# A change to a kernel

A Trainium2 kernel in Tile. Each change is traced through the code before it is run; then its result is given, and at the end why.

## The inputs

From the reference program:

~~~python
D_MODEL = 1024
BATCH = 1
SEQ = 256
DEPTH = 2
N_A_LAYERS = DEPTH // 2
N_B_LAYERS = DEPTH - N_A_LAYERS
D_FF = 2816
MACARON_WEIGHT = 0.5
D_RNN = D_MODEL
LRU_HEADS = 4
LRU_BLOCK = D_RNN // LRU_HEADS
CONV_WIDTH = 4
LRU_C = 8.0
N_HEADS = 8
HEAD_DIM = D_MODEL // N_HEADS
MOBA_BLOCK = 256
MOBA_TOPK = 3
Q_CHUNK = 16
N_BUCKETS = 32
MAX_DISTANCE = 128
RMS_EPS = 1e-6
kernel_name = "yoco_rglru_moba_macaron"
_drawn_inputs = setup_inputs
def setup_inputs(seed: int = 0) -> dict:
    key = jax.random.key(seed)
    ks = iter(jax.random.split(key, 64))
    def nrm(shape, scale):
        return jax.random.normal(next(ks), shape, jnp.float32) * scale
    def gain(shape):
        return 1.0 + nrm(shape, 0.05)
    d, f = D_MODEL, D_FF
    u = jax.random.uniform(next(ks), (N_A_LAYERS, D_RNN), jnp.float32, 0.9, 0.999)
    return {
        "x": nrm((BATCH, SEQ, d), 1.0),
        "ffn1_pre_g": gain((DEPTH, d)),
        "ffn1_post_g": gain((DEPTH, d)),
        "ffn1_w_gate": nrm((DEPTH, d, f), d ** -0.5),
        "ffn1_w_up": nrm((DEPTH, d, f), d ** -0.5),
        "ffn1_w_down": nrm((DEPTH, f, d), f ** -0.5),
        "ffn2_pre_g": gain((DEPTH, d)),
        "ffn2_post_g": gain((DEPTH, d)),
        "ffn2_w_gate": nrm((DEPTH, d, f), d ** -0.5),
        "ffn2_w_up": nrm((DEPTH, d, f), d ** -0.5),
        "ffn2_w_down": nrm((DEPTH, f, d), f ** -0.5),
        "mix_pre_g": gain((DEPTH, d)),
        "mix_post_g": gain((DEPTH, d)),
        "lru_w_in": nrm((N_A_LAYERS, d, 2 * D_RNN), d ** -0.5),
        "lru_b_in": nrm((N_A_LAYERS, 2 * D_RNN), 0.02),
        "lru_conv_w": nrm((N_A_LAYERS, CONV_WIDTH, D_RNN), CONV_WIDTH ** -0.5),
        "lru_conv_b": nrm((N_A_LAYERS, D_RNN), 0.02),
        "lru_w_r": nrm((N_A_LAYERS, LRU_HEADS, LRU_BLOCK, LRU_BLOCK), LRU_BLOCK ** -0.5),
        "lru_b_r": nrm((N_A_LAYERS, D_RNN), 0.02),
        "lru_w_i": nrm((N_A_LAYERS, LRU_HEADS, LRU_BLOCK, LRU_BLOCK), LRU_BLOCK ** -0.5),
        "lru_b_i": nrm((N_A_LAYERS, D_RNN), 0.02),
        "lru_lambda": jnp.log(u / (1.0 - u)),
        "lru_w_out": nrm((N_A_LAYERS, D_RNN, d), D_RNN ** -0.5),
        "lru_b_out": nrm((N_A_LAYERS, d), 0.02),
        "kv_norm_g": gain((d,)),
        "w_kv": nrm((d, 2 * N_HEADS * HEAD_DIM), d ** -0.5),
        "attn_w_q": nrm((N_B_LAYERS, d, N_HEADS * HEAD_DIM), d ** -0.5),
        "attn_w_o": nrm((N_B_LAYERS, N_HEADS * HEAD_DIM, d), (N_HEADS * HEAD_DIM) ** -0.5),
        "rel_bias": nrm((N_HEADS, N_BUCKETS), 0.5),
    }
def setup_inputs(seed=0):
    import zlib
    import numpy as np
    out = dict(_drawn_inputs(seed))
    spreads = {}
    factors = {'lru_b_r': 8.0, 'lru_b_i': 8.0}
    for name, (base, spread) in spreads.items():
        noise = np.random.default_rng([zlib.crc32(name.encode()), seed]).standard_normal(out[name].shape)
        drawn = base * np.exp(spread * noise) if base else spread * noise
        out[name] = __import__('jax').numpy.asarray(drawn.astype(out[name].dtype))
    for name, factor in factors.items():
        out[name] = (out[name] * factor).astype(out[name].dtype)
    return out
~~~

## The kernel

This version passes the check below.

~~~python
import math
from contextlib import ExitStack
import concourse.bass as bass
import concourse.tile as tile
from concourse import mybir
from concourse.masks import make_identity
from concourse._compat import with_exitstack
F32 = mybir.dt.float32
F32R = mybir.dt.float32r
BF16 = mybir.dt.bfloat16
AF = mybir.ActivationFunctionType
ALU = mybir.AluOpType
AX = mybir.AxisListType
P = 128
D = 1024
S = 256
NT = S // P
KD = D // P
FF = 2816
FC = 256
NFC = FF // FC
NH = 8
HD = 128
NB = 32
CW = 4
EPS = 1e-6
LRU_C = 8.0
WB = 512
NEG = -1.0e30
AHEAD = 4
WBUFS = 5
RBUFS = 3
KB1 = 12
KB2 = 8
class Prog:
    def __init__(self):
        self.steps = []
    def add(self, fn, *pieces):
        self.steps.append((fn, pieces))
    def run(self, prepare, ahead):
        order, seen = [], set()
        for _, pieces in self.steps:
            for p in pieces:
                if p not in seen:
                    seen.add(p)
                    order.append(p)
        at = {p: n for n, p in enumerate(order)}
        done = 0
        used = -1
        for fn, pieces in self.steps:
            for p in pieces:
                used = max(used, at[p])
            while done < len(order) and done <= used + ahead:
                prepare(order[done])
                done += 1
            fn()
@with_exitstack
def trunk_kernel(ctx, tc, t, out):
    nc = tc.nc
    cp = ctx.enter_context(tc.tile_pool(name="cp", bufs=1))
    wp = ctx.enter_context(tc.tile_pool(name="wp", bufs=WBUFS))
    ws = ctx.enter_context(tc.tile_pool(name="ws", bufs=2))
    ps = ctx.enter_context(tc.tile_pool(name="ps", bufs=2, space=bass.MemoryType.PSUM))
    prog = Prog()
    uid = [0]
    def nm(s):
        uid[0] += 1
        return f"{s}_{uid[0]}"
    def big(dtype=F32, shape=(P, D)):
        return ws.tile(list(shape), dtype, tag="big", name=nm("big"), bufs=11)
    def kb1(dtype=F32):
        return ws.tile([P, S], dtype, tag="kb1", name=nm("kb1"), bufs=KB1)
    def acc(tt):
        return ps.tile([P, D], F32, tag=f"acc{tt}", name=nm("acc"), bufs=1)
    def bank():
        return ps.tile([P, 512], F32, tag="bank", name=nm("bank"), bufs=2)
    def trb():
        return ps.tile([P, 512], F32, tag="trb", name=nm("trb"), bufs=2)
    def small(w=1):
        return ws.tile([P, w], F32, tag=f"small{w}", name=nm("small"), bufs=12)
    x0 = t["x"].rearrange("b s d -> (b s) d")
    x = []
    for tt in range(NT):
        xt = cp.tile([P, D], F32, tag=f"x{tt}", name=f"x{tt}")
        nc.sync.dma_start(xt, x0[tt * P:(tt + 1) * P, :])
        x.append(xt)
    ident = cp.tile([P, P], F32, tag="ident", name="ident")
    make_identity(nc, ident)
    mhalf = cp.tile([P, 1], F32, tag="mhalf", name="mhalf")
    nc.gpsimd.memset(mhalf, -0.5)
    rows = cp.tile([P, P], F32, tag="rows", name="rows")
    nc.vector.memset(rows, 0.0)
    lrow = cp.tile([P, P], F32, tag="lrow", name="lrow")
    nc.vector.memset(lrow, 0.0)
    col_of = {}
    at = 0
    for name, n in (("ffn1_pre_g", 16), ("mix_pre_g", 16), ("ffn2_pre_g", 16), ("kv_norm_g", 8),
                    ("lru_b_in", 16), ("lru_conv_w", 32), ("lru_conv_b", 8), ("lru_b_r", 8),
                    ("lru_b_i", 8)):
        a = t[name]
        if len(a.shape) == 1:
            src = a.rearrange("(k p) -> k p", p=P)
        elif len(a.shape) == 2:
            src = a.rearrange("l (k p) -> (l k) p", p=P)
        else:
            src = a.rearrange("l w (k p) -> (l w k) p", p=P)
        nc.scalar.dma_start(rows[at:at + n, :], src)
        col_of[name] = at
        at += n
    nc.scalar.dma_start(lrow[:KD, :], t["lru_lambda"].rearrange("l (k p) -> (l k) p", p=P))
    cols = cp.tile([P, 2, P], F32, tag="cols", name="cols")
    pc = trb()
    nc.tensor.transpose(pc[:, 0:P], rows, ident)
    nc.tensor.transpose(pc[:, P:2 * P], lrow, ident)
    nc.vector.tensor_copy(cols, pc[:, 0:2 * P].rearrange("p (a b) -> p a b", b=P))
    def col(name, i, n=1):
        c = col_of[name] + i
        return cols[:, 0, c:c + n]
    lam = cols[:, 1, 0:KD]
    sp = cp.tile([P, 6, KD], F32, tag="sp", name="sp")
    spp, spn = sp[:, 4, :], sp[:, 5, :]
    def lru_consts():
        e, z, z2, pl = sp[:, 0, :], sp[:, 1, :], sp[:, 2, :], sp[:, 3, :]
        nc.scalar.activation(e, lam, AF.Abs)
        nc.scalar.activation(e, e, AF.Exp, scale=-1.0)
        nc.vector.tensor_scalar(z, e, 2.0, None, op0=ALU.add)
        nc.vector.reciprocal(z, z)
        nc.vector.tensor_mul(z, e, z)
        nc.vector.tensor_mul(z2, z, z)
        nc.vector.memset(pl, 2.0 / 17.0)
        for c in (15, 13, 11, 9, 7, 5, 3, 1):
            nc.vector.tensor_mul(pl, pl, z2)
            nc.vector.tensor_scalar(pl, pl, 2.0 / c, None, op0=ALU.add)
        nc.vector.tensor_mul(pl, pl, z)
        nc.vector.tensor_scalar(z, lam, -1.0, 0.0, op0=ALU.mult, op1=ALU.max)
        nc.vector.tensor_add(pl, pl, z)
        nc.vector.tensor_scalar(spp, pl, LRU_C, None, op0=ALU.mult)
        nc.vector.tensor_scalar(spn, pl, -LRU_C, None, op0=ALU.mult)
    pieces = {}
    def prepare(key):
        kind = key[0]
        raw = wp.tile([P, 2048], F32, tag="raw", name=nm("raw"), bufs=RBUFS)
        if kind == "gu":
            _, gate, up, l, c, kh = key
            v = raw.rearrange("p (k g f) -> p k g f", k=4, g=2)
            for g, name in ((0, gate), (1, up)):
                src = t[name][l, kh * 512:(kh + 1) * 512, c * FC:(c + 1) * FC]
                nc.sync.dma_start(v[:, :, g, :], src.rearrange("(k p) f -> p k f", p=P))
        elif kind == "rows":
            _, name, l, k2 = key
            src = t[name][l, k2 * 256:(k2 + 1) * 256, :]
            nc.sync.dma_start(raw.rearrange("p (k f) -> p k f", k=2),
                              src.rearrange("(k p) f -> p k f", p=P))
        elif kind == "cols":
            _, name, l, c, kh = key
            a = t[name] if l is None else t[name][l]
            src = a[kh * 512:(kh + 1) * 512, c * WB:(c + 1) * WB]
            nc.sync.dma_start(raw.rearrange("p (k f) -> p k f", k=4),
                              src.rearrange("(k p) f -> p k f", p=P))
        else:
            _, name, l = key
            nc.sync.dma_start(raw.rearrange("p (k f) -> p k f", k=8),
                              t[name][l].rearrange("h (k p) j -> p (h k) j", p=P))
        hi = wp.tile([P, 2048], F32R, tag="whi", name=nm("whi"))
        lo = wp.tile([P, 2048], F32R, tag="wlo", name=nm("wlo"))
        nc.scalar.activation(hi, raw, AF.Copy)
        nc.vector.tensor_sub(lo, raw, hi.bitcast(F32))
        pieces[key] = (hi, lo)
    def mm3(o, a, b, start, stop):
        nc.tensor.matmul(o, a[0], b[0], start=start, stop=False)
        nc.tensor.matmul(o, a[0], b[1], start=False, stop=False)
        nc.tensor.matmul(o, a[1], b[0], start=False, stop=stop)
    def split(hi, lo, src):
        nc.scalar.activation(hi, src, AF.Copy)
        nc.vector.tensor_sub(lo, src, hi.bitcast(F32))
    def rstd_of(src, half):
        junk = ws.tile([P, D], BF16, tag="kb2", name=nm("junk"), bufs=KB2)
        ss, m, r = small(), small(), small()
        nc.scalar.activation(junk, src, AF.Square, accum_out=ss)
        f = 4.0 if half else 1.0
        nc.gpsimd.tensor_scalar(m, ss, f / D, f * EPS, op0=ALU.mult, op1=ALU.add)
        nc.gpsimd.tensor_tensor(r, m, mhalf, op=ALU.pow)
        return r
    def gain(name, l):
        g = ws.tile([P, D], F32, tag="gain", name=nm("gain"), bufs=2)
        a = t[name][l:l + 1, :]
        nc.sync.dma_start(g, a.broadcast_to([P, D]))
        return g
    def post(tt, src, g, half, split_out=None):
        r = rstd_of(src, half)
        for h in range(2):
            sl = slice(h * 512, (h + 1) * 512)
            y = ws.tile([P, 512], F32, tag="kb2", name=nm("y"), bufs=KB2)
            nc.vector.scalar_tensor_tensor(y, src[:, sl], r, g[:, sl], op0=ALU.mult, op1=ALU.mult)
            nc.vector.tensor_add(x[tt][:, sl], x[tt][:, sl], y)
            if split_out is not None:
                nc.sync.dma_start(split_out[:, sl], x[tt][:, sl])
    def pre(tt, name, i):
        hi, lo = big(F32R), big(F32R)
        for h in range(2):
            pt = trb()
            for k in range(4):
                kk = 4 * h + k
                nc.tensor.transpose(pt[:, k * P:(k + 1) * P], x[tt][:, kk * P:(kk + 1) * P], ident)
            xg = ws.tile([P, 512], F32, tag="kb2", name=nm("xg"), bufs=KB2)
            nc.vector.tensor_tensor(xg.rearrange("p (k s) -> p k s", k=4),
                                    pt.rearrange("p (k s) -> p k s", k=4),
                                    col(name, i * KD + 4 * h, 4).unsqueeze(2).to_broadcast([P, 4, P]),
                                    op=ALU.mult)
            sl = slice(h * 512, (h + 1) * 512)
            split(hi[:, sl], lo[:, sl], xg)
        r = rstd_of(x[tt], False)
        return (hi, lo), r
    def stat(a, k):
        return a[0][:, k * P:(k + 1) * P], a[1][:, k * P:(k + 1) * P]
    def ffn(which, l, pre_state, after):
        gate, up, down = (f"ffn{which}_w_{n}" for n in ("gate", "up", "down"))
        hT, psum_acc, gus, hid = {}, {}, {}, {}
        g = {}
        def load_gain():
            g[0] = gain(f"ffn{which}_post_g", l)
        prog.add(load_gain)
        def gu(c, tt):
            keys = [("gu", gate, up, l, c, kh) for kh in range(2)]
            def go():
                (xa, r) = pre_state[tt]
                b = bank()
                for kh in range(2):
                    w = pieces[keys[kh]]
                    wv = [a.rearrange("p (k f) -> p k f", k=4) for a in w]
                    for k in range(4):
                        mm3(b, stat(xa, 4 * kh + k), [a[:, k, :] for a in wv],
                            kh == 0 and k == 0, kh == 1 and k == 3)
                sl = ws.tile([P, FC], F32, tag="kb1", name=nm("sil"), bufs=KB1)
                hd = ws.tile([P, FC], F32, tag="kb1", name=nm("hid"), bufs=KB1)
                nc.scalar.activation(sl, b[:, 0:FC], AF.Silu, scale=r)
                nc.vector.scalar_tensor_tensor(hd, b[:, FC:], r, sl, op0=ALU.mult, op1=ALU.mult)
                hid[c, tt] = hd
            prog.add(go, *keys)
        def tr(c, tt):
            def go():
                pt = trb()
                hd = hid.pop((c, tt))
                for k in range(2):
                    nc.tensor.transpose(pt[:, k * P:(k + 1) * P], hd[:, k * P:(k + 1) * P], ident)
                hi = ws.tile([P, FC], F32R, tag="kb1", name=nm("hThi"), bufs=KB1)
                lo = ws.tile([P, FC], F32R, tag="kb1", name=nm("hTlo"), bufs=KB1)
                split(hi, lo, pt[:, 0:FC])
                hT[c, tt] = (hi, lo)
            prog.add(go)
        def dn(c, tt, ks=(0, 1)):
            key = ("rows", down, l, c)
            for k in ks:
                def go(k=k):
                    if c == 0 and k == 0:
                        psum_acc[tt] = acc(tt)
                    o = psum_acc[tt]
                    w = [a.rearrange("p (k f) -> p k f", k=2) for a in pieces[key]]
                    for h in range(2):
                        sl = slice(h * 512, (h + 1) * 512)
                        mm3(o[:, sl], stat(hT[c, tt], k), [a[:, k, sl] for a in w],
                            c == 0 and k == 0, c == NFC - 1 and k == 1)
                prog.add(go, key)
        L = NFC - 1
        order = [(0, 0), (1, 0), (0, 1), (1, 1)] + [(c, tt) for c in range(2, L) for tt in range(NT)]
        for n, u in enumerate(order):
            gu(*u)
            if n >= 1:
                tr(*order[n - 1])
            if n >= 2:
                dn(*order[n - 2])
        gu(L, 0)
        tr(L - 1, 1)
        dn(L - 1, 0, (0,))
        tr(L, 0)
        dn(L - 1, 0, (1,))
        dn(L, 0)
        prog.add(lambda: after(0, psum_acc[0], g[0]))
        gu(L, 1)
        dn(L - 1, 1, (0,))
        tr(L, 1)
        dn(L - 1, 1, (1,))
        dn(L, 1)
        prog.add(lambda: after(1, psum_acc[1], g[0]))
    def between(name, i, state, half=True):
        def after(tt, src, g):
            post(tt, src, g, half)
            state[tt] = pre(tt, name, i)
        return after
    def linear(name, l, c, tt, state, use):
        keys = [("cols", name, l, c, kh) for kh in range(2)]
        def go():
            xa, r = state[tt]
            b = bank()
            for kh in range(2):
                w = [a.rearrange("p (k f) -> p k f", k=4) for a in pieces[keys[kh]]]
                for k in range(4):
                    mm3(b, stat(xa, 4 * kh + k), [a[:, k, :] for a in w],
                        kh == 0 and k == 0, kh == 1 and k == 3)
            use(b, r)
        prog.add(go, *keys)
    def recurrent(l, state, after):
        st = {}
        def start():
            st["g"] = gain("mix_post_g", l)
            bo = ws.tile([P, D], F32, tag="gain", name=nm("bout"), bufs=2)
            nc.sync.dma_start(bo, t["lru_b_out"][l:l + 1, :].broadcast_to([P, D]))
            st["bo"] = bo
        prog.add(start)
        def proj(c, tt):
            def use(b, r):
                sb = ws.tile([P, WB], F32, tag="kb2", name=nm("psb"), bufs=KB2)
                nc.scalar.activation(sb, b, AF.Copy, scale=r)
                st["sb", c, tt] = sb
            linear("lru_w_in", l, c, tt, state, use)
        def turn(c):
            def go():
                st["pt", c] = []
                if c < 2:
                    xp = big(shape=(P, 4, S))
                    st["xp", c] = xp
                else:
                    st["ge", c] = big(shape=(P, 4, S))
                for b2 in range(2):
                    pt = trb().rearrange("p (c s) -> p c s", c=2)
                    for ci in range(2):
                        ct = 2 * b2 + ci
                        for tt in range(NT):
                            nc.tensor.transpose(pt[:, ci, tt * P:(tt + 1) * P],
                                                st["sb", c, tt][:, ct * P:(ct + 1) * P], ident)
                        bias = col("lru_b_in", 16 * l + 4 * c + ct)
                        if c < 2:
                            nc.scalar.activation(xp[:, ct, :], pt[:, ci, :], AF.Identity, bias=bias)
                        else:
                            nc.scalar.activation(st["ge", c][:, ct, :], pt[:, ci, :], AF.Gelu_apprx_tanh,
                                                 bias=bias)
            prog.add(go)
        def conv(c):
            def go():
                xp = st["xp", c]
                cv = big(shape=(P, 4, S))
                hi, lo = big(F32R, (P, 4, S)), big(F32R, (P, 4, S))
                for ct in range(4):
                    k = 4 * c + ct
                    wcol = [col("lru_conv_w", (l * CW + w) * KD + k) for w in range(CW)]
                    nc.scalar.activation(cv[:, ct, :], xp[:, ct, :], AF.Identity, scale=wcol[3],
                                         bias=col("lru_conv_b", l * KD + k))
                    for w in (2, 1, 0):
                        back = CW - 1 - w
                        nc.vector.scalar_tensor_tensor(cv[:, ct, back:], xp[:, ct, 0:S - back], wcol[w],
                                                       cv[:, ct, back:], op0=ALU.mult, op1=ALU.add)
                split(hi, lo, cv)
                st["cv", c], st["cvs", c] = cv, (hi, lo)
            prog.add(go)
        def gates(c):
            kr, ki = ("heads", "lru_w_r", l), ("heads", "lru_w_i", l)
            def go():
                rr, ii = big(shape=(P, 4, S)), big(shape=(P, 4, S))
                hi, lo = st["cvs", c]
                for hh in range(2):
                    h = 2 * c + hh
                    for jt in range(2):
                        b = bank().rearrange("p (g s) -> p g s", g=2)
                        for gi, key in ((0, kr), (1, ki)):
                            w = [a.rearrange("p (k f) -> p k f", k=8) for a in pieces[key]]
                            for kt in range(2):
                                mm3(b[:, gi, :], [a[:, 2 * h + kt, jt * P:(jt + 1) * P] for a in w],
                                    (hi[:, 2 * hh + kt, :], lo[:, 2 * hh + kt, :]), kt == 0, kt == 1)
                        ct = 2 * hh + jt
                        k = l * KD + 4 * c + ct
                        nc.scalar.activation(rr[:, ct, :], b[:, 0, :], AF.Sigmoid, bias=col("lru_b_r", k))
                        nc.scalar.activation(ii[:, ct, :], b[:, 1, :], AF.Sigmoid, bias=col("lru_b_i", k))
                st["r", c], st["i", c] = rr, ii
            prog.add(go, kr, ki)
        def scan(c):
            def go():
                rr, ii, cv = st["r", c], st["i", c], st["cv", c]
                th, a, u = big(shape=(P, 4, S)), big(shape=(P, 4, S)), ii
                nc.vector.tensor_mul(u, ii, cv)
                for ct in range(4):
                    k = 4 * c + ct
                    nc.scalar.activation(th[:, ct, :], rr[:, ct, :], AF.Tanh, scale=spp[:, k:k + 1])
                for ct in range(4):
                    k = 4 * c + ct
                    nc.scalar.activation(a[:, ct, :], rr[:, ct, :], AF.Exp, scale=spn[:, k:k + 1])
                a2 = rr
                nc.scalar.activation(a2, a, AF.Square)
                nc.vector.scalar_tensor_tensor(th, a2, 1.0, th, op0=ALU.add, op1=ALU.mult)
                nc.scalar.activation(th, th, AF.Sqrt)
                nc.vector.tensor_mul(u, u, th)
                h = cv
                for ct in range(4):
                    nc.vector.tensor_tensor_scan(h[:, ct, :], a[:, ct, :], u[:, ct, :], 0.0,
                                                 op0=ALU.mult, op1=ALU.add)
                st["h", c] = h
            prog.add(go)
        def gated(c):
            def go():
                h = st["h", c]
                hi, lo = big(F32R, (P, 4, S)), big(F32R, (P, 4, S))
                nc.vector.tensor_mul(h, h, st["ge", 2 + c])
                split(hi, lo, h)
                st["hs", c] = (hi, lo)
            prog.add(go)
        def o_proj(k, tt):
            key = ("rows", "lru_w_out", l, k // 2)
            def go():
                if k == 0:
                    st["acc", tt] = acc(tt)
                o = st["acc", tt]
                hi, lo = st["hs", k // 4]
                a = (hi[:, k % 4, tt * P:(tt + 1) * P], lo[:, k % 4, tt * P:(tt + 1) * P])
                w = [b.rearrange("p (k f) -> p k f", k=2) for b in pieces[key]]
                for h in range(2):
                    sl = slice(h * 512, (h + 1) * 512)
                    mm3(o[:, sl], a, [b[:, k % 2, sl] for b in w], k == 0, k == KD - 1)
            prog.add(go, key)
        def fin(tt):
            def go():
                m = big()
                nc.vector.tensor_add(m, st["acc", tt], st["bo"])
                after(tt, m, st["g"])
            prog.add(go)
        proj(0, 0)
        proj(0, 1)
        turn(0)
        proj(1, 0)
        conv(0)
        proj(1, 1)
        gates(0)
        turn(1)
        scan(0)
        proj(2, 0)
        conv(1)
        proj(2, 1)
        gates(1)
        turn(2)
        scan(1)
        proj(3, 0)
        gated(0)
        proj(3, 1)
        for k in range(2):
            for tt in range(NT):
                o_proj(k, tt)
        turn(3)
        for k in range(2, 4):
            for tt in range(NT):
                o_proj(k, tt)
        gated(1)
        for tt in range(NT):
            for k in range(4, 8):
                o_proj(k, tt)
            fin(tt)
    kvt = {}
    def shared_kv(state):
        def proj(c, tt):
            def use(b, r):
                if c < 2:
                    sb = ws.tile([P, WB], F32, tag="kb2", name=nm("psb"), bufs=KB2)
                    nc.scalar.activation(sb, b, AF.Copy, scale=r)
                    kvt["sb", c, tt] = sb
                else:
                    if (c, tt) == (2, 0):
                        kvt["v"] = [big() for _ in range(NT)]
                    sl = slice((c - 2) * WB, (c - 1) * WB)
                    nc.scalar.activation(kvt["v"][tt][:, sl], b, AF.Copy, scale=r)
            linear("w_kv", None, c, tt, state, use)
        def turn(c):
            def go():
                kt = big(shape=(P, 4, S))
                for b2 in range(2):
                    pt = trb().rearrange("p (c s) -> p c s", c=2)
                    for ci in range(2):
                        ct = 2 * b2 + ci
                        for tt in range(NT):
                            nc.tensor.transpose(pt[:, ci, tt * P:(tt + 1) * P],
                                                kvt["sb", c, tt][:, ct * P:(ct + 1) * P], ident)
                    nc.vector.tensor_copy(kt[:, 2 * b2:2 * b2 + 2, :], pt)
                kvt["k", c] = kt
            prog.add(go)
        proj(0, 0)
        proj(1, 0)
        proj(0, 1)
        proj(1, 1)
        turn(0)
        proj(2, 0)
        turn(1)
        proj(2, 1)
        proj(3, 0)
        proj(3, 1)
    tb = cp.tile([P, NH, S], F32, tag="tb", name="tb")
    def bias_tables():
        Y = 512
        oh = big(shape=(P, Y))
        nc.scalar.dma_start(oh[:NB, 0:Y], t["onehot"])
        rb = small(8)
        nc.scalar.dma_start(rb[:NB, 0:NH], t["rel_bias"].rearrange("h b -> b h"))
        b = bank()
        nc.tensor.matmul(b[:NH, :], rb[:NB, 0:NH], oh[:NB, 0:Y], start=True, stop=True)
        rr = big(shape=(P, Y))
        nc.vector.memset(rr[:NH, S:], NEG)
        nc.vector.tensor_copy(rr[:NH, 0:S], b[:NH, 0:S])
        dp = ctx.enter_context(tc.tile_pool(name="dp", bufs=1, space=bass.MemoryType.DRAM))
        scratch = dp.tile([NH, P, Y], F32, tag="skew", name="skew")
        nc.scalar.dma_start(scratch, rr[:NH, 0:Y].unsqueeze(1).to_broadcast([NH, P, Y]))
        src = bass.AP(tensor=scratch.tensor, offset=scratch.offset + 127,
                      ap=[[Y - 1, P], [P * Y, NH], [1, S]])
        nc.scalar.dma_start(tb, src)
    def attention(j, l, state, after):
        st = {}
        scale = HD ** -0.5
        def start():
            st["g"] = gain("mix_post_g", l)
        prog.add(start)
        def proj(c, tt):
            def use(b, r):
                sb = ws.tile([P, WB], F32, tag="kb2", name=nm("psb"), bufs=KB2)
                nc.scalar.activation(sb, b, AF.Copy, scale=r)
                st["sb", c, tt] = sb
            linear("attn_w_q", j, c, tt, state, use)
        def turn(c, b2):
            def go():
                pt = trb().rearrange("p (c s) -> p c s", c=2)
                for ci in range(2):
                    ct = 2 * b2 + ci
                    for tt in range(NT):
                        nc.tensor.transpose(pt[:, ci, tt * P:(tt + 1) * P],
                                            st["sb", c, tt][:, ct * P:(ct + 1) * P], ident)
                hi = ws.tile([P, 2, S], F32R, tag="kb2", name=nm("qhi"), bufs=KB2)
                lo = ws.tile([P, 2, S], F32R, tag="kb2", name=nm("qlo"), bufs=KB2)
                split(hi, lo, pt)
                st["q", 4 * c + 2 * b2] = (hi[:, 0, :], lo[:, 0, :])
                st["q", 4 * c + 2 * b2 + 1] = (hi[:, 1, :], lo[:, 1, :])
            prog.add(go)
        def scores(h, ti):
            def go():
                w = (ti + 1) * P
                b = bank()
                q = [a[:, ti * P:(ti + 1) * P] for a in st["q", h]]
                if ti == 0:
                    st["k", h] = kb1(F32R), kb1(F32R)
                    split(*st["k", h], kvt["k", h // 4][:, h % 4, :])
                kk = [a[:, 0:w] for a in st["k", h]]
                mm3(b[:, 0:w], q, kk, True, True)
                s = ws.tile([P, S], F32, tag="kb1", name=nm("s"), bufs=KB1)
                nc.vector.scalar_tensor_tensor(s[:, 0:w], b[:, 0:w], scale, tb[:, h, S - w:],
                                               op0=ALU.mult, op1=ALU.add)
                mx, sm, ri = small(), small(), small()
                nc.vector.tensor_reduce(mx, s[:, 0:w], axis=AX.X, op=ALU.max, negate=True)
                nc.scalar.activation(s[:, 0:w], s[:, 0:w], AF.Exp, bias=mx, accum_out=sm)
                nc.vector.reciprocal(ri, sm)
                nc.vector.tensor_scalar(s[:, 0:w], s[:, 0:w], ri, None, op0=ALU.mult)
                st["p", h, ti] = s
            prog.add(go)
        def mix(h):
            def go():
                pt = trb()
                p0, p1 = st["p", h, 0], st["p", h, 1]
                nc.tensor.transpose(pt[:, 0:P], p0[:, 0:P], ident)
                nc.tensor.transpose(pt[:, P:2 * P], p1[:, 0:P], ident)
                nc.tensor.transpose(pt[:, 2 * P:3 * P], p1[:, P:2 * P], ident)
                hi = ws.tile([P, 3 * P], F32R, tag="kb2", name=nm("pThi"), bufs=KB2)
                lo = ws.tile([P, 3 * P], F32R, tag="kb2", name=nm("pTlo"), bufs=KB2)
                split(hi, lo, pt[:, 0:3 * P])
                b = bank()
                vs = kb1(F32R), kb1(F32R)
                for jt in range(2):
                    sl = slice(jt * HD, (jt + 1) * HD)
                    split(vs[0][:, sl], vs[1][:, sl], kvt["v"][jt][:, h * HD:(h + 1) * HD])
                v = [[a[:, jt * HD:(jt + 1) * HD] for a in vs] for jt in range(2)]
                mm3(b[:, 0:S], v[0], (hi[:, 0:S], lo[:, 0:S]), True, False)
                mm3(b[:, P:S], v[1], (hi[:, S:], lo[:, S:]), False, True)
                oh = ws.tile([P, S], F32R, tag="kb1", name=nm("ohi"), bufs=KB1)
                ol = ws.tile([P, S], F32R, tag="kb1", name=nm("olo"), bufs=KB1)
                split(oh, ol, b[:, 0:S])
                st["o", h] = (oh, ol)
            prog.add(go)
        def o_proj(h, tt):
            key = ("rows", "attn_w_o", j, h // 2)
            def go():
                if h == 0:
                    st["acc", tt] = acc(tt)
                o = st["acc", tt]
                a = [b[:, tt * P:(tt + 1) * P] for b in st["o", h]]
                w = [b.rearrange("p (k f) -> p k f", k=2) for b in pieces[key]]
                for hf in range(2):
                    sl = slice(hf * 512, (hf + 1) * 512)
                    mm3(o[:, sl], a, [b[:, h % 2, sl] for b in w], h == 0, h == NH - 1)
            prog.add(go, key)
        proj(0, 0)
        proj(0, 1)
        turn(0, 0)
        turn(0, 1)
        proj(1, 0)
        for h in (0, 1):
            scores(h, 0)
            scores(h, 1)
        proj(1, 1)
        mix(0)
        mix(1)
        turn(1, 0)
        turn(1, 1)
        for h in range(2, 8):
            scores(h, 0)
            scores(h, 1)
            for tt in range(NT):
                o_proj(h - 2, tt)
            mix(h)
        for tt in range(NT):
            o_proj(6, tt)
            o_proj(7, tt)
            prog.add(lambda tt=tt: after(tt, st["acc", tt], st["g"]))
    s1 = {}
    def begin():
        for tt in range(NT):
            s1[tt] = pre(tt, "ffn1_pre_g", 0)
        lru_consts()
        bias_tables()
    prog.add(begin)
    s2, s3, s4, s5, s6, s7 = ({} for _ in range(6))
    ffn(1, 0, s1, between("mix_pre_g", 0, s2))
    recurrent(0, s2, between("ffn2_pre_g", 0, s3, half=False))
    ffn(2, 0, s3, between("kv_norm_g", 0, s4))
    shared_kv(s4)
    prog.add(lambda: s5.update({tt: pre(tt, "ffn1_pre_g", 1) for tt in range(NT)}))
    ffn(1, 1, s5, between("mix_pre_g", 1, s6))
    attention(0, 1, s6, between("ffn2_pre_g", 1, s7, half=False))
    def last(tt, src, g):
        post(tt, src, g, True, out.rearrange("b s d -> (b s) d")[tt * P:(tt + 1) * P, :])
    ffn(2, 1, s7, last)
    prog.run(prepare, AHEAD)
_INS = ["x", "ffn1_pre_g", "ffn1_post_g", "ffn1_w_gate", "ffn1_w_up", "ffn1_w_down",
        "ffn2_pre_g", "ffn2_post_g", "ffn2_w_gate", "ffn2_w_up", "ffn2_w_down",
        "mix_pre_g", "mix_post_g", "lru_w_in", "lru_b_in", "lru_conv_w", "lru_conv_b",
        "lru_w_r", "lru_b_r", "lru_w_i", "lru_b_i", "lru_lambda", "lru_w_out", "lru_b_out",
        "kv_norm_g", "w_kv", "attn_w_q", "attn_w_o", "rel_bias"]
_OUTS = [((1, S, D), "float32")]
def _onehot():
    import numpy as np
    n = np.maximum(255 - np.arange(512), 0)
    exact = NB // 2
    nf = np.maximum(n, 1).astype(np.float32)
    large = exact + (np.log(nf / np.float32(exact)) / np.float32(math.log(128 / exact))
                     * np.float32(NB - exact)).astype(np.int32)
    bucket = np.where(n < exact, n, np.minimum(large, NB - 1))
    return (np.arange(NB)[:, None] == bucket[None, :]).astype(np.float32)
def kernel(**inputs):
    import numpy as _np
    import concourse.bacc as _bacc
    import concourse.tile as _tile
    from concourse import mybir as _mybir
    from concourse.bass_utils import run_bass_kernel_spmd as _run
    nc = _bacc.Bacc("TRN2", target_bir_lowering=False, num_devices=1)
    arrays, args = {}, {}
    given = {name: inputs[name] for name in _INS}
    given["onehot"] = _onehot()
    for name, a in given.items():
        a = _np.ascontiguousarray(a)
        arrays[f"in_{name}_dram"] = a
        args[name] = nc.dram_tensor(f"in_{name}_dram", a.shape, _mybir.dt.from_np(a.dtype),
                                    kind="ExternalInput").ap()
    outs = []
    for i, (shape, dtype) in enumerate(_OUTS):
        dt = _mybir.dt.from_np(_np.dtype(dtype))
        outs.append(nc.dram_tensor(f"out_{i}_dram", shape, dt, kind="ExternalOutput").ap())
    with _tile.TileContext(nc) as tc:
        trunk_kernel(tc, args, *outs)
    r = _run(nc, [arrays], core_ids=[0])
    got = tuple(r.results[0][f"out_{i}_dram"] for i in range(len(_OUTS)))
    return got[0]
~~~

## The check

Each version is built for the chip and then run in the instruction-level simulator with its race detector on. The run must end, and the outputs must be finite and agree with the reference within bounds. A version can fail by a data race, a semaphore race, a deadlock, NaN or inf, wrong values, a read of memory that it has not written, or a refusal by the build. The simulator fills memory that was never written with NaN and refuses most reads of bytes that still belong to an earlier tile. Tile gives a tile its slot at its first write; tiles of one tag take their slots in the order in which the code first writes them, while other ready work may be reordered; a deadlock over slots is found when the kernel is built.

## Change 1, to the kernel above

~~~diff
--- before.py
+++ after.py
@@ -29,9 +29,11 @@
 NEG = -1.0e30
 AHEAD = 4
 WBUFS = 5
-RBUFS = 3
+RBUFS = 5
+SPLIT = 512
+BIGS = 15
 KB1 = 12
-KB2 = 8
+KB2 = 6
 class Prog:
     def __init__(self):
         self.steps = []
@@ -67,7 +69,7 @@
         uid[0] += 1
         return f"{s}_{uid[0]}"
     def big(dtype=F32, shape=(P, D)):
-        return ws.tile(list(shape), dtype, tag="big", name=nm("big"), bufs=11)
+        return ws.tile(list(shape), dtype, tag="big", name=nm("big"), bufs=BIGS)
     def kb1(dtype=F32):
         return ws.tile([P, S], dtype, tag="kb1", name=nm("kb1"), bufs=KB1)
     def acc(tt):
@@ -88,38 +90,34 @@
     make_identity(nc, ident)
     mhalf = cp.tile([P, 1], F32, tag="mhalf", name="mhalf")
     nc.gpsimd.memset(mhalf, -0.5)
-    rows = cp.tile([P, P], F32, tag="rows", name="rows")
-    nc.vector.memset(rows, 0.0)
-    lrow = cp.tile([P, P], F32, tag="lrow", name="lrow")
-    nc.vector.memset(lrow, 0.0)
     col_of = {}
-    at = 0
-    for name, n in (("ffn1_pre_g", 16), ("mix_pre_g", 16), ("ffn2_pre_g", 16), ("kv_norm_g", 8),
-                    ("lru_b_in", 16), ("lru_conv_w", 32), ("lru_conv_b", 8), ("lru_b_r", 8),
-                    ("lru_b_i", 8)):
-        a = t[name]
-        if len(a.shape) == 1:
-            src = a.rearrange("(k p) -> k p", p=P)
-        elif len(a.shape) == 2:
-            src = a.rearrange("l (k p) -> (l k) p", p=P)
-        else:
-            src = a.rearrange("l w (k p) -> (l w k) p", p=P)
-        nc.scalar.dma_start(rows[at:at + n, :], src)
-        col_of[name] = at
-        at += n
-    nc.scalar.dma_start(lrow[:KD, :], t["lru_lambda"].rearrange("l (k p) -> (l k) p", p=P))
-    cols = cp.tile([P, 2, P], F32, tag="cols", name="cols")
-    pc = trb()
-    nc.tensor.transpose(pc[:, 0:P], rows, ident)
-    nc.tensor.transpose(pc[:, P:2 * P], lrow, ident)
-    nc.vector.tensor_copy(cols, pc[:, 0:2 * P].rearrange("p (a b) -> p a b", b=P))
+    cols = {}
+    def load_rows(tag, names):
+        rows = cp.tile([P, P], F32, tag="rows", name=nm("rows"))
+        nc.vector.memset(rows, 0.0)
+        at = 0
+        for name, n in names:
+            a = t[name]
+            if len(a.shape) == 1:
+                src = a.rearrange("(k p) -> k p", p=P)
+            elif len(a.shape) == 2:
+                src = a.rearrange("l (k p) -> (l k) p", p=P)
+            else:
+                src = a.rearrange("l w (k p) -> (l w k) p", p=P)
+            nc.scalar.dma_start(rows[at:at + n, :], src)
+            col_of[name] = (tag, at)
+            at += n
+        cols[tag] = cp.tile([P, P], F32, tag=f"cols{tag}", name=nm("cols"))
+        pc = trb()
+        nc.tensor.transpose(pc[:, 0:P], rows, ident)
+        nc.vector.tensor_copy(cols[tag], pc[:, 0:P])
     def col(name, i, n=1):
-        c = col_of[name] + i
-        return cols[:, 0, c:c + n]
-    lam = cols[:, 1, 0:KD]
+        tag, c = col_of[name]
+        return cols[tag][:, c + i:c + i + n]
     sp = cp.tile([P, 6, KD], F32, tag="sp", name="sp")
     spp, spn = sp[:, 4, :], sp[:, 5, :]
     def lru_consts():
+        lam = col("lru_lambda", 0, KD)
         e, z, z2, pl = sp[:, 0, :], sp[:, 1, :], sp[:, 2, :], sp[:, 3, :]
         nc.scalar.activation(e, lam, AF.Abs)
         nc.scalar.activation(e, e, AF.Exp, scale=-1.0)
@@ -134,37 +132,43 @@
         nc.vector.tensor_mul(pl, pl, z)
         nc.vector.tensor_scalar(z, lam, -1.0, 0.0, op0=ALU.mult, op1=ALU.max)
         nc.vector.tensor_add(pl, pl, z)
-        nc.vector.tensor_scalar(spp, pl, LRU_C, None, op0=ALU.mult)
+        nc.vector.tensor_scalar(spp, pl, LRU_C / 2, None, op0=ALU.mult)
         nc.vector.tensor_scalar(spn, pl, -LRU_C, None, op0=ALU.mult)
     pieces = {}
     def prepare(key):
         kind = key[0]
-        raw = wp.tile([P, 2048], F32, tag="raw", name=nm("raw"), bufs=RBUFS)
-        if kind == "gu":
-            _, gate, up, l, c, kh = key
-            v = raw.rearrange("p (k g f) -> p k g f", k=4, g=2)
-            for g, name in ((0, gate), (1, up)):
-                src = t[name][l, kh * 512:(kh + 1) * 512, c * FC:(c + 1) * FC]
-                nc.sync.dma_start(v[:, :, g, :], src.rearrange("(k p) f -> p k f", p=P))
-        elif kind == "rows":
-            _, name, l, k2 = key
-            src = t[name][l, k2 * 256:(k2 + 1) * 256, :]
-            nc.sync.dma_start(raw.rearrange("p (k f) -> p k f", k=2),
-                              src.rearrange("(k p) f -> p k f", p=P))
-        elif kind == "cols":
-            _, name, l, c, kh = key
-            a = t[name] if l is None else t[name][l]
-            src = a[kh * 512:(kh + 1) * 512, c * WB:(c + 1) * WB]
-            nc.sync.dma_start(raw.rearrange("p (k f) -> p k f", k=4),
-                              src.rearrange("(k p) f -> p k f", p=P))
-        else:
-            _, name, l = key
-            nc.sync.dma_start(raw.rearrange("p (k f) -> p k f", k=8),
-                              t[name][l].rearrange("h (k p) j -> p (h k) j", p=P))
         hi = wp.tile([P, 2048], F32R, tag="whi", name=nm("whi"))
         lo = wp.tile([P, 2048], F32R, tag="wlo", name=nm("wlo"))
-        nc.scalar.activation(hi, raw, AF.Copy)
-        nc.vector.tensor_sub(lo, raw, hi.bitcast(F32))
+        for half in range(2):
+            raw = wp.tile([P, 1024], F32, tag="raw", name=nm("raw"), bufs=RBUFS)
+            if kind == "gu":
+                _, gate, up, l, c, kh = key
+                src = t[up if half else gate][l, kh * 512:(kh + 1) * 512, c * FC:(c + 1) * FC]
+                src = src.rearrange("(k p) f -> p k f", p=P)
+                sub, n = [a.rearrange("p (k g f) -> p k g f", k=4, g=2)[:, :, half, :] for a in (hi, lo)], 4
+            else:
+                sub = [a[:, half * 1024:(half + 1) * 1024] for a in (hi, lo)]
+                if kind == "rows":
+                    _, name, l, k2 = key
+                    k = 2 * k2 + half
+                    src, n = t[name][l, k * P:(k + 1) * P, :].rearrange("p (k f) -> p k f", k=4), 4
+                elif kind == "cols":
+                    _, name, l, c, kh = key
+                    a = t[name] if l is None else t[name][l]
+                    k = 4 * kh + 2 * half
+                    src = a[k * P:(k + 2) * P, c * WB:(c + 1) * WB].rearrange("(k p) f -> p k f", p=P)
+                    n = 2
+                else:
+                    _, name, l = key
+                    src = t[name][l, 2 * half:2 * half + 2].rearrange("h (k p) j -> p (h k) j", p=P)
+                    n = 4
+                sub = [a.rearrange("p (k f) -> p k f", k=n) for a in sub]
+            rv = raw.rearrange("p (k f) -> p k f", k=n)
+            nc.sync.dma_start(rv, src)
+            for q in range(0, n, n // 2):
+                sl = slice(q, q + n // 2)
+                nc.scalar.activation(sub[0][:, sl, :], rv[:, sl, :], AF.Copy)
+                nc.vector.tensor_sub(sub[1][:, sl, :], rv[:, sl, :], sub[0][:, sl, :].bitcast(F32))
         pieces[key] = (hi, lo)
     def mm3(o, a, b, start, stop):
         nc.tensor.matmul(o, a[0], b[0], start=start, stop=False)
@@ -213,7 +217,7 @@
         return (hi, lo), r
     def stat(a, k):
         return a[0][:, k * P:(k + 1) * P], a[1][:, k * P:(k + 1) * P]
-    def ffn(which, l, pre_state, after):
+    def ffn(which, l, pre_state, after, middle=None):
         gate, up, down = (f"ffn{which}_w_{n}" for n in ("gate", "up", "down"))
         hT, psum_acc, gus, hid = {}, {}, {}, {}
         g = {}
@@ -264,6 +268,8 @@
         L = NFC - 1
         order = [(0, 0), (1, 0), (0, 1), (1, 1)] + [(c, tt) for c in range(2, L) for tt in range(NT)]
         for n, u in enumerate(order):
+            if n == 6 and middle is not None:
+                prog.add(middle)
             gu(*u)
             if n >= 1:
                 tr(*order[n - 1])
@@ -375,22 +381,23 @@
         def scan(c):
             def go():
                 rr, ii, cv = st["r", c], st["i", c], st["cv", c]
-                th, a, u = big(shape=(P, 4, S)), big(shape=(P, 4, S)), ii
+                s, q, u = big(shape=(P, 4, S)), big(shape=(P, 4, S)), ii
                 nc.vector.tensor_mul(u, ii, cv)
                 for ct in range(4):
                     k = 4 * c + ct
-                    nc.scalar.activation(th[:, ct, :], rr[:, ct, :], AF.Tanh, scale=spp[:, k:k + 1])
+                    nc.scalar.activation(s[:, ct, :], rr[:, ct, :], AF.Sigmoid, scale=spn[:, k:k + 1])
                 for ct in range(4):
                     k = 4 * c + ct
-                    nc.scalar.activation(a[:, ct, :], rr[:, ct, :], AF.Exp, scale=spn[:, k:k + 1])
-                a2 = rr
-                nc.scalar.activation(a2, a, AF.Square)
-                nc.vector.scalar_tensor_tensor(th, a2, 1.0, th, op0=ALU.add, op1=ALU.mult)
-                nc.scalar.activation(th, th, AF.Sqrt)
-                nc.vector.tensor_mul(u, u, th)
+                    nc.scalar.activation(rr[:, ct, :], rr[:, ct, :], AF.Tanh, scale=spp[:, k:k + 1])
+                nc.vector.tensor_scalar(q, s, -1.0, 1.0, op0=ALU.mult, op1=ALU.add)
+                nc.vector.reciprocal(q, q)
+                nc.vector.tensor_mul(u, u, q)
+                nc.vector.tensor_mul(s, s, q)
+                nc.scalar.activation(rr, rr, AF.Sqrt)
+                nc.vector.tensor_mul(u, u, rr)
                 h = cv
                 for ct in range(4):
-                    nc.vector.tensor_tensor_scan(h[:, ct, :], a[:, ct, :], u[:, ct, :], 0.0,
+                    nc.vector.tensor_tensor_scan(h[:, ct, :], s[:, ct, :], u[:, ct, :], 0.0,
                                                  op0=ALU.mult, op1=ALU.add)
                 st["h", c] = h
             prog.add(go)
@@ -422,28 +429,25 @@
                 after(tt, m, st["g"])
             prog.add(go)
         proj(0, 0)
+        proj(1, 0)
         proj(0, 1)
         turn(0)
-        proj(1, 0)
         conv(0)
         proj(1, 1)
+        turn(1)
         gates(0)
-        turn(1)
+        conv(1)
+        proj(2, 0)
         scan(0)
-        proj(2, 0)
-        conv(1)
+        gates(1)
         proj(2, 1)
-        gates(1)
+        scan(1)
         turn(2)
-        scan(1)
         proj(3, 0)
+        proj(3, 1)
         gated(0)
-        proj(3, 1)
-        for k in range(2):
-            for tt in range(NT):
-                o_proj(k, tt)
         turn(3)
-        for k in range(2, 4):
+        for k in range(4):
             for tt in range(NT):
                 o_proj(k, tt)
         gated(1)
@@ -478,17 +482,8 @@
                     nc.vector.tensor_copy(kt[:, 2 * b2:2 * b2 + 2, :], pt)
                 kvt["k", c] = kt
             prog.add(go)
-        proj(0, 0)
-        proj(1, 0)
-        proj(0, 1)
-        proj(1, 1)
-        turn(0)
-        proj(2, 0)
-        turn(1)
-        proj(2, 1)
-        proj(3, 0)
-        proj(3, 1)
-    tb = cp.tile([P, NH, S], F32, tag="tb", name="tb")
+        return proj, turn
+    tb = []
     def bias_tables():
         Y = 512
         oh = big(shape=(P, Y))
@@ -503,10 +498,12 @@
         dp = ctx.enter_context(tc.tile_pool(name="dp", bufs=1, space=bass.MemoryType.DRAM))
         scratch = dp.tile([NH, P, Y], F32, tag="skew", name="skew")
         nc.scalar.dma_start(scratch, rr[:NH, 0:Y].unsqueeze(1).to_broadcast([NH, P, Y]))
-        src = bass.AP(tensor=scratch.tensor, offset=scratch.offset + 127,
-                      ap=[[Y - 1, P], [P * Y, NH], [1, S]])
-        nc.scalar.dma_start(tb, src)
-    def attention(j, l, state, after):
+        for q in range(2):
+            src = bass.AP(tensor=scratch.tensor, offset=scratch.offset + 127 + 4 * q * P * Y,
+                          ap=[[Y - 1, P], [P * Y, 4], [1, S]])
+            tb.append(big(shape=(P, 4, S)))
+            nc.scalar.dma_start(tb[q], src)
+    def attention(j, l, state, kv_state, after):
         st = {}
         scale = HD ** -0.5
         def start():
@@ -520,14 +517,15 @@
             linear("attn_w_q", j, c, tt, state, use)
         def turn(c, b2):
             def go():
+                if b2 == 0:
+                    st["qs", c] = big(F32R, (P, 4, S)), big(F32R, (P, 4, S))
                 pt = trb().rearrange("p (c s) -> p c s", c=2)
                 for ci in range(2):
                     ct = 2 * b2 + ci
                     for tt in range(NT):
                         nc.tensor.transpose(pt[:, ci, tt * P:(tt + 1) * P],
                                             st["sb", c, tt][:, ct * P:(ct + 1) * P], ident)
-                hi = ws.tile([P, 2, S], F32R, tag="kb2", name=nm("qhi"), bufs=KB2)
-                lo = ws.tile([P, 2, S], F32R, tag="kb2", name=nm("qlo"), bufs=KB2)
+                hi, lo = [a[:, 2 * b2:2 * b2 + 2, :] for a in st["qs", c]]
                 split(hi, lo, pt)
                 st["q", 4 * c + 2 * b2] = (hi[:, 0, :], lo[:, 0, :])
                 st["q", 4 * c + 2 * b2 + 1] = (hi[:, 1, :], lo[:, 1, :])
@@ -543,7 +541,7 @@
                 kk = [a[:, 0:w] for a in st["k", h]]
                 mm3(b[:, 0:w], q, kk, True, True)
                 s = ws.tile([P, S], F32, tag="kb1", name=nm("s"), bufs=KB1)
-                nc.vector.scalar_tensor_tensor(s[:, 0:w], b[:, 0:w], scale, tb[:, h, S - w:],
+                nc.vector.scalar_tensor_tensor(s[:, 0:w], b[:, 0:w], scale, tb[h // 4][:, h % 4, S - w:],
                                                op0=ALU.mult, op1=ALU.add)
                 mx, sm, ri = small(), small(), small()
                 nc.vector.tensor_reduce(mx, s[:, 0:w], axis=AX.X, op=ALU.max, negate=True)
@@ -570,10 +568,10 @@
                 v = [[a[:, jt * HD:(jt + 1) * HD] for a in vs] for jt in range(2)]
                 mm3(b[:, 0:S], v[0], (hi[:, 0:S], lo[:, 0:S]), True, False)
                 mm3(b[:, P:S], v[1], (hi[:, S:], lo[:, S:]), False, True)
-                oh = ws.tile([P, S], F32R, tag="kb1", name=nm("ohi"), bufs=KB1)
-                ol = ws.tile([P, S], F32R, tag="kb1", name=nm("olo"), bufs=KB1)
-                split(oh, ol, b[:, 0:S])
-                st["o", h] = (oh, ol)
+                if h % 4 == 0:
+                    st["os", h // 4] = big(F32R, (P, 4, S)), big(F32R, (P, 4, S))
+                st["o", h] = [a[:, h % 4, :] for a in st["os", h // 4]]
+                split(*st["o", h], b[:, 0:S])
             prog.add(go)
         def o_proj(h, tt):
             key = ("rows", "attn_w_o", j, h // 2)
@@ -587,44 +585,65 @@
                     sl = slice(hf * 512, (hf + 1) * 512)
                     mm3(o[:, sl], a, [b[:, h % 2, sl] for b in w], h == 0, h == NH - 1)
             prog.add(go, key)
+        kv_proj, kv_turn = shared_kv(kv_state)
+        for c in range(2):
+            kv_proj(c, 0)
+            kv_proj(c, 1)
+            kv_turn(c)
+        kv_proj(2, 0)
+        kv_proj(2, 1)
         proj(0, 0)
         proj(0, 1)
         turn(0, 0)
         turn(0, 1)
-        proj(1, 0)
-        for h in (0, 1):
+        for h in range(3):
             scores(h, 0)
             scores(h, 1)
+        proj(1, 0)
         proj(1, 1)
+        kv_proj(3, 0)
         mix(0)
+        scores(3, 0)
+        scores(3, 1)
         mix(1)
+        kv_proj(3, 1)
         turn(1, 0)
         turn(1, 1)
-        for h in range(2, 8):
+        mix(2)
+        for h in range(4, 8):
             scores(h, 0)
             scores(h, 1)
-            for tt in range(NT):
-                o_proj(h - 2, tt)
-            mix(h)
-        for tt in range(NT):
-            o_proj(6, tt)
-            o_proj(7, tt)
-            prog.add(lambda tt=tt: after(tt, st["acc", tt], st["g"]))
-    s1 = {}
+            o_proj(h - 4, 0)
+            o_proj(h - 4, 1)
+            mix(h - 1)
+        o_proj(4, 0)
+        mix(7)
+        for h in range(5, 8):
+            o_proj(h, 0)
+        prog.add(lambda: after(0, st["acc", 0], st["g"]))
+        for h in range(4, 8):
+            o_proj(h, 1)
+        prog.add(lambda: after(1, st["acc", 1], st["g"]))
+    s1, s2, s3, s4, s5, s6, s7 = ({} for _ in range(7))
     def begin():
+        load_rows("first", (("ffn1_pre_g", 16),))
         for tt in range(NT):
             s1[tt] = pre(tt, "ffn1_pre_g", 0)
+    begin()
+    def later():
+        load_rows("rest", (("mix_pre_g", 16), ("ffn2_pre_g", 16), ("kv_norm_g", 8), ("lru_b_in", 16),
+                           ("lru_conv_w", 32), ("lru_conv_b", 8), ("lru_b_r", 8), ("lru_b_i", 8),
+                           ("lru_lambda", 8)))
         lru_consts()
-        bias_tables()
-    prog.add(begin)
-    s2, s3, s4, s5, s6, s7 = ({} for _ in range(6))
-    ffn(1, 0, s1, between("mix_pre_g", 0, s2))
+    def both(tt, src, g):
+        post(tt, src, g, True)
+        s5[tt] = pre(tt, "ffn1_pre_g", 1)
+        s4[tt] = pre(tt, "kv_norm_g", 0)
+    ffn(1, 0, s1, between("mix_pre_g", 0, s2), later)
     recurrent(0, s2, between("ffn2_pre_g", 0, s3, half=False))
-    ffn(2, 0, s3, between("kv_norm_g", 0, s4))
-    shared_kv(s4)
-    prog.add(lambda: s5.update({tt: pre(tt, "ffn1_pre_g", 1) for tt in range(NT)}))
-    ffn(1, 1, s5, between("mix_pre_g", 1, s6))
-    attention(0, 1, s6, between("ffn2_pre_g", 1, s7, half=False))
+    ffn(2, 0, s3, both)
+    ffn(1, 1, s5, between("mix_pre_g", 1, s6), bias_tables)
+    attention(0, 1, s6, s4, between("ffn2_pre_g", 1, s7, half=False))
     def last(tt, src, g):
         post(tt, src, g, True, out.rearrange("b s d -> (b s) d")[tt * P:(tt + 1) * P, :])
     ffn(2, 1, s7, last)
~~~

### Trace

1. The hunks in order.
 - Constants: `RBUFS` 3→5, `BIGS` = 15 (tag `big` was 11), `KB2` 8→6, unused `SPLIT`.
 - `big()` uses `BIGS`.
 - Setup rows become `load_rows`, with tags `rows`, `colsfirst`, `colsrest` and one `trb` bank per call.
 - `spp` takes `LRU_C / 2`.
 - `prepare` loads two 4 KiB halves and splits each in two parts.
 - `ffn` gains `middle`, run at n == 6.
 - `scan` uses Sigmoid and Tanh.
 - The recurrent steps are reordered.
 - `shared_kv` returns `proj, turn`; `tb` becomes two `big` tiles.
 - `attention` runs the KV work itself, and q and o splits move into `big`.
 - The attention schedule and the top level change; `both` computes s5 and s4 together.

2. Space per partition.
 - `cp`: x 8192, ident 512, rows 512, two cols 1024, sp 192, mhalf 4, about 10.2 KiB.
 - `wp`: raw 5×4 KiB, whi 40 KiB, wlo 40 KiB, 100 KiB in all.
 - `ws`: big 60, kb1 12, kb2 12, gain 8, which is 92 KiB, plus small tiles of 48 + 384 bytes.
 - The sum is 10436 + 102400 + 94208 + 432 = 207476 bytes, about 202.6 KiB. The Trainium skill's SBUF page gives about 208 KiB usable. It fits, with room for padding of the small tiles.
 - PSUM is acc0 2 + acc1 2 + bank 2 + trb 2 = 8 banks, unchanged.

3. `load_rows`. "first" fills rows 0..15 over a memset of all 128. "rest" counts 16+16+8+16+32+8+8+8+8 = 120 rows, under 128. Does any `col` read "rest" before `later`? `begin()` uses only `ffn1_pre_g`. `later` is added at n == 6 of the first ffn, and `mix_pre_g` is read in `after` at its end. `lru_consts` gets `lam` from "rest" right after the load. The second `rows` tile waits only for the first transpose. Closed.

4. `prepare`, by kind.
 - gu: half 0 takes gate into g=0 and half 1 takes up into g=1, `[P,4,256]` on both sides.
 - rows: k = 2*k2 + half goes to columns half*1024.., matching the old k=2 view.
 - cols: k = 4*kh + 2*half, two row blocks of 512, matching the old k=4 view.
 - heads: heads 2*half and 2*half+1 give four blocks of 256.
 - q runs 0,2 for n=4 and 0,1 for n=2, so all 2048 columns of hi and lo are written. Closed.

5. `scan`. With a = exp(-y), s = sigmoid(-y) = a/(1+a). So q = 1/(1-s) = 1+a and s*q = a. Also 1-a² = (1+a)²·tanh(y/2), which gives the factor q·sqrt(tanh(y/2)), and `spp` carries the half. The Sigmoid reads of rr are traced before Tanh overwrites rr. y is never negative (and at most about 8·0.105), so 1-s is at least 1/2, never near 0. Closed.

6. Recurrent slots. s2 holds 4 bigs.
 - Through conv(0): xp0, cv0, hi0, lo0 reach 8, and xp0 dies.
 - xp1 brings 8; gates(0) brings 10 and frees hi0, lo0.
 - conv(1) reaches 11, then frees xp1. scan(0) adds s and q: 12.
 - After that the count falls. All are under 15.
 - kb2 holds at most 3 sb tiles at `turn(0)`.
 - Pieces: at proj(2,0) the live ones are r, i and two cols, which is 4 of 5. Closed.

7. `both` and the second ffn. s5 and s4 hold 4 bigs each: `hi, lo = big(F32R), big(F32R)` for two tt. `bias_tables` at n == 6 adds oh and rr, then tb[0] and tb[1]: 8+2+2 = 12 at most. oh and rr then die, leaving 10. The `between` step replaces s5 by s6, so attention starts with s4 (4), s6 (4), tb (2) = 10. s4 was computed before ffn(1,1) changes x, as the KV path requires.

8. Attention, `big` slots, step by step.
 - kv_proj(0,·), kv_turn(0): kt0, 11.
 - kv_proj(1,·), kv_turn(1): kt1, 12.
 - kv_proj(2,0), (2,1): `kvt["v"] = [big() for _ in range(NT)]`, both first written here: 14.
 - proj(0,0), proj(0,1): only kb2 tiles.
 - turn(0,0): `st["qs", c] = big(F32R, (P, 4, S)), big(F32R, (P, 4, S))`. hi is number 15 and lo is number 16.

 Has any of the 14 died? s4[tt] is read by kv_proj(3,tt), s6[tt] by proj(1,tt), tb and kt by scores, and v by mix. All of those come later in the code, so lo has no slot when its first write is traced.

9. Can later work be pulled ahead to free one? The shortest ways are proj(1,0), which ends s6[0], and kv_proj(3,0), which ends s4[0]. Neither reads q. Both take `b = bank()`, tag `bank`, two slots. The code writes six scores banks first:

 `for h in range(3): scores(h, 0); scores(h, 1)`.

 scores(0,0) takes the first bank with `matmul(o, a[0], b[0])`, where a[0] is q hi. Its third product `a[1], b[0]` reads q lo, which is unwritten. The reader that would release the bank, `scalar_tensor_tensor(s[:, 0:w], b[:, 0:w], ...)`, waits for that product. scores(0,1) takes the second bank in the same state. scores(1,0) needs a third bank, and proj(1,0)'s bank may only be first written after it.

10. The ring is closed. q lo waits for a `big` slot; a slot waits for proj(1,0) or kv_proj(3,0); their bank waits behind scores(1,0)'s; that waits for scores(0,0) to release its bank; and that waits for q lo.
 - Could scores free tb or kt0 itself? Their last reads are in scores(3,1), behind the same lo.
 - Could v be freed? It is read in mix(7).
 - Could lo take its slot before v? Tiles of the tag are first written in code order, so no.

 No schedule escapes.

11. Remaining places.
 - tb offset 127 + 4*q*P*Y selects heads 4q..4q+3, and `tb[h // 4][:, h % 4, ...]` matches.
 - kb1 in scores 0..2 holds six s tiles and two k tiles, 8 of 12.
 - `st["os", 0]` would come at mix(0), after both proj(1,·) and kv_proj(3,0), so it is not the first shortage.
 - o_proj(4..7, 1) follow `after(0)` with acc1 still open, which is legal because acc0 and acc1 are separate tiles.

12. Weighing. Arithmetic, layouts and space close. The one fault is certain on every schedule: 16 live `big` tiles against 15 at turn(0,0), with the releasing projections stuck behind the scores in tag `bank`. The forecast is a deadlock over slots, found when the kernel is built.

Verdict before the run: it deadlocks (chance of passing: 4 in 100).

### Result

The version deadlocked.

~~~text
DeadlockException: Deadlock detected!
Tile big_1170_6349 (needed by I-6356, InstTensorTensor from kernel.py::179) is waiting for a slot of tag 'big' of pool 'ws' (bufs=15); all of that tag's slots are held by big_1082_5865, big_1083_5866, big_1104_5965, big_1105_5966, big_1127_6076, big_1142_6171, big_1154_6237, big_1155_6238, big_1169_6348, big_767_4219, big_768_4220, big_799_4346, big_800_4347, big_881_4759, big_882_4761.
Tile whi_1213_6468 (needed by I-6472, InstActivation from kernel.py::170) is waiting for a slot of tag 'whi' of pool 'wp' (bufs=5); all of that tag's slots are held by whi_1145_6184, whi_1149_6198, whi_1157_6266, whi_1161_6280, whi_1209_6454.
Tile raw_1228_6558 (needed by I-6559, InstDMACopy from kernel.py::167) is waiting for a slot of tag 'raw' of pool 'wp' (bufs=5); all of that tag's slots are held by raw_1215_6470, raw_1216_6476, raw_1223_6538, raw_1224_6544, raw_1227_6552.
If the tiles on a line above must be live at the same time, raise bufs= for their tag or give some of them another tag.
  line 685, in kernel: with _tile.TileContext(nc) as tc:
~~~

## Trying a fix

Steps 8 to 10 found it: big_1169 and big_1170 are the hi and lo of st["qs", 0], sixteenth against bufs=15. The whi and raw lines are prefetch queued behind it. A repair must end one state before turn(0, 0); moving kv_proj(3, 0) ends s4[0] without more space.

~~~diff
--- before.py
+++ after.py
@@ -593,4 +593,5 @@
         kv_proj(2, 0)
         kv_proj(2, 1)
+        kv_proj(3, 0)
         proj(0, 0)
         proj(0, 1)
@@ -602,5 +603,4 @@
         proj(1, 0)
         proj(1, 1)
-        kv_proj(3, 0)
         mix(0)
         scores(3, 0)
~~~

After kv_proj(3, 0) the live big tiles fall from 14 to 12, and turn(0, 0) makes 14 of 15. The proj(1) steps end s6 before mix(0) adds two. The third w_kv column pair now stays in whi longer, two of five slots, but the q pieces are released by steps that need nothing later. Space and arithmetic do not change. The remaining risk is a fault in the untested numerics or tail, which this deadlock hid. Chance of passing: 87 in 100.

The patched version passed the check.

The pass confirms that ending `s4[0]` before `turn(0, 0)` cures the shortage and the ring; it says nothing of a chip, where it was not run. `kv_proj(3, 0)` no longer stands between `proj(1, 1)` and `mix(0)`. "A repair must end one state" is false: a 16th slot adds 4096 bytes to 207476, under 208 KiB before padding. "The third w_kv column pair" is the fourth, c = 3.

## Why change 1 failed

The deciding rule is the stated one on first writes: tiles of one tag are first written in code order, so neither a later `big` tile nor a later `bank` tile can pass a blocked one. The slot count comes from the code and the message.

Before the change q hi and lo sat in `kb2`, `tb` in `cp`, and the KV work ended before `ffn(1, 1, ...)`, so these tiles and states never met in `big`.

On a chip. The build stops while the instructions are being ordered, so no program exists and nothing reaches a chip.

The trace in hindsight. The forecast was right, by the true cause. Steps 7 to 9 decided it: 10 tiles at entry, 14 before q, then the ring through `bank`.

Step 10 is false in "Their last reads are in scores(3,1)". `kt0` is read only under `if ti == 0`, so last in `scores(3, 0)`; `tb[0]` is last read in `scores(3, 1)`, and `tb[1]` in `scores(7, 1)`. All still lie behind q lo.

The deadlock shows that the scheduler found no order that frees a slot. The patched version shows that a changed code order does, with `BIGS` left at 15.

To carry over. When a change moves tiles into a shared tag or interleaves two phases, count the live tiles at each first write. Where the count passes the slots, check whether each step that would free one waits for a reader of the blocked tile, directly or through a second tag whose holders wait for such a reader.
